# A change to a kernel

A Trainium2 kernel in raw Bass. Each change is traced through the code before it is run; then its result is given, and at the end why.

## The inputs

From the reference program:

~~~python
D_MODEL = 2048
BATCH = 1
SEQ = 256
DEPTH = 1
DEC_BATCH = 8
DEC_SEQ = 1
PAST_LEN = 256
PAGE_SIZE = 128
N_META = 16
SB_HEADS = 16
SB_HEAD_DIM = 64
D_ATTN = SB_HEADS * SB_HEAD_DIM
SB_SCALE = SB_HEAD_DIM ** -0.5
SB_BIAS_INIT = -7.0
Q_BLOCK = 128
D_CONV = D_MODEL // 2
CONV_WIDTH = 31
PEER_HEADS = 8
PEER_N_KEYS = 128
PEER_N_EXPERTS = PEER_N_KEYS * PEER_N_KEYS
PEER_QUERY_DIM = 256
PEER_HALF = PEER_QUERY_DIM // 2
PEER_TOPK = 16
PEER_TOKEN_CHUNK = 128
IN_COLS = 3 * D_ATTN + 2 * D_CONV + 2 * D_MODEL
SPLITS = (D_ATTN, 2 * D_ATTN, 3 * D_ATTN, 3 * D_ATTN + 2 * D_CONV, 3 * D_ATTN + 2 * D_CONV + D_MODEL)
RMS_EPS = 1e-6
LN_EPS = 1e-5
kernel_name = "hybrid_stickbreak_conformer_peer_step"
_drawn_inputs = setup_inputs
def setup_inputs(seed: int = 0) -> dict:
    key = jax.random.key(seed)
    ks = jax.random.split(key, 24)
    n_pages = PAST_LEN // PAGE_SIZE
    n_used = DEC_BATCH * n_pages
    n_pool = n_used + (n_used + 3) // 4
    f32 = jnp.float32
    def nrm(k, shape, scale):
        return jax.random.normal(k, shape, f32) * scale
    page_table = jax.random.permutation(ks[0], n_pool)[:n_used].reshape(DEC_BATCH, n_pages).astype(jnp.int32)
    return {
        'x_prompt': nrm(ks[1], (BATCH, SEQ, D_MODEL), 1.0),
        'x_sample': nrm(ks[2], (DEC_BATCH, DEC_SEQ, D_MODEL), 1.0),
        'cache_k': nrm(ks[3], (DEPTH, n_pool, PAGE_SIZE, SB_HEADS, SB_HEAD_DIM), 1.0),
        'cache_v': nrm(ks[4], (DEPTH, n_pool, PAGE_SIZE, SB_HEADS, SB_HEAD_DIM), 1.0),
        'state_conv': nrm(ks[5], (DEPTH, DEC_BATCH, CONV_WIDTH - 1, D_CONV), 0.5),
        'page_table': page_table,
        'meta_tokens': nrm(ks[6], (N_META, D_MODEL), 1.0),
        'norm_mix_g': 1.0 + nrm(ks[7], (DEPTH, D_MODEL), 0.02),
        'w_in': nrm(ks[8], (DEPTH, D_MODEL, IN_COLS), D_MODEL ** -0.5),
        'sb_bias': SB_BIAS_INIT + nrm(ks[22], (DEPTH, SB_HEADS), 0.1),
        'w_dw': nrm(ks[9], (DEPTH, CONV_WIDTH, D_CONV), CONV_WIDTH ** -0.5),
        'b_dw': nrm(ks[10], (DEPTH, D_CONV), 0.02),
        'conv_ln_g': 1.0 + nrm(ks[11], (DEPTH, D_CONV), 0.02),
        'conv_ln_b': nrm(ks[12], (DEPTH, D_CONV), 0.02),
        'w_branch_attn': nrm(ks[13], (DEPTH, D_ATTN, D_MODEL), D_ATTN ** -0.5),
        'w_branch_conv': nrm(ks[14], (DEPTH, D_CONV, D_MODEL), D_CONV ** -0.5),
        'w_out': nrm(ks[15], (DEPTH, D_MODEL, D_MODEL), D_MODEL ** -0.5),
        'norm_ffn_g': 1.0 + nrm(ks[16], (DEPTH, D_MODEL), 0.02),
        'w_query': nrm(ks[17], (DEPTH, D_MODEL, PEER_HEADS * PEER_QUERY_DIM), D_MODEL ** -0.5),
        'sub_keys': nrm(ks[18], (DEPTH, 2, PEER_N_KEYS, PEER_HALF), PEER_HALF ** -0.5),
        'expert_u': nrm(ks[19], (DEPTH, PEER_N_EXPERTS, D_MODEL), D_MODEL ** -0.5),
        'expert_v': nrm(ks[20], (DEPTH, PEER_N_EXPERTS, D_MODEL), 0.5 * PEER_HEADS ** -0.5),
        'norm_final_g': 1.0 + nrm(ks[21], (D_MODEL,), 0.02),
    }
def setup_inputs(seed=0):
    import zlib
    import numpy as np
    out = dict(_drawn_inputs(seed))
    spreads = {}
    factors = {'cache_k': 3.058,
     'cache_v': 2.873,
     'sb_bias': 8.0,
     'b_dw': 3.749,
     'conv_ln_g': 4.952,
     'conv_ln_b': 5.439,
     'w_branch_attn': 2.854,
     'norm_ffn_g': 4.301,
     'norm_final_g': 2.759}
    for name, (base, spread) in spreads.items():
        noise = np.random.default_rng([zlib.crc32(name.encode()), seed]).standard_normal(out[name].shape)
        drawn = base * np.exp(spread * noise) if base else spread * noise
        out[name] = __import__('jax').numpy.asarray(drawn.astype(out[name].dtype))
    for name, factor in factors.items():
        out[name] = (out[name] * factor).astype(out[name].dtype)
    return out
~~~

## The kernel

This version passes the check below. Parts that the changes do not touch are left out, as marked.

~~~python
from contextlib import ExitStack
import concourse.bass as bass
from concourse import mybir
F32 = mybir.dt.float32
F32R = mybir.dt.float32r
U32 = mybir.dt.uint32
I32 = mybir.dt.int32
ACT = mybir.ActivationFunctionType
ALU = mybir.AluOpType
AX_X = mybir.AxisListType.X
P = 128
D = 2048
KD = D // P
SEQ, DEC, META = 256, 8, 16
LIVE = SEQ + DEC
NT = LIVE + META
HEADS, HD = 16, 64
DA = HEADS * HD
KA = DA // P
DC = 1024
KC = DC // P
# ... lines 22 to 32 left out
PAIR_Q, PAIR_V, PAIR_GLU, PAIR_IN = 4, 12, 20, T_IN // 2
# ... lines 34 to 54 left out
def program(nc, ctx, weights, xT, gains, u_tiles, expert_v, v_rows, cache_k, cache_v, stateT, page_table, sb_bias,
# ... lines 56 to 69 left out
    ones = place("ones", at["ident"], [P, P])
    iota = place("iota", at["ones"], [P, P])
# ... lines 72 to 82 left out
    dw = place("dw", at["pen"], [P, KC, TAPS])
    cvec = place("cvec", at["dw"], [P, 3, KC])
# ... lines 85 to 102 left out
    yc = place("yc", at["x"], [P, KC, LIVE])
    attn = place("attn", at["yc"], [P, KA, LIVE])
    qkv = place("qkv", at["attn"], [P, 3 * KA, NT])
# ... lines 106 to 112 left out
    cv = place("cv", at["h_lo"], [P, KC, PADC + META + SEQ])
    st = place("st", at["cv"], [P, KC * DEC * PADC + PADC])
    sg = place("sg", at["st"], [P, NT])
    stp = place("stp", at["sg"], [P, DEC, PADC])
    stn = place("stn", at["stp"], [P, KC, DEC])
# ... lines 118 to 135 left out
    kvbd = place("kvbd", at["sp_hi"], [P, 2 * KA, GH * META])
# ... lines 137 to 155 left out
    QK = at["attn"]
    at_p = [place("at_hi", QK, [P, KA, LIVE], F32R), place("at_lo", QK + 8448, [P, KA, LIVE], F32R)]
    cv_p = [place("cv_hi", QK + 16896, [P, KC, LIVE], F32R), place("cv_lo", QK + 25344, [P, KC, LIVE], F32R)]
# ... lines 159 to 162 left out
    acc2 = place("acc2", at["work2"], [P, LIVE])
    rstd2 = place("rstd2", at["acc2"], [P, LIVE])
# ... lines 165 to 213 left out
    ps = ctx.enter_context(nc.psum_tensor("ps", [P, 8, 512], F32))
# ... lines 215 to 247 left out
    def split_lo(dve, q0, k):
        dve.wait_ge(hi_done, q0 + k + 2 * RAW + 1)
        dve.wait_ge(mm_done, q0 + k + 1)
        nc.vector.tensor_tensor(lo[k % SPLIT][:], raw_quarter(k), hi[k % SPLIT][:].bitcast(F32),
                                ALU.subtract).then_inc(lo_done, 1)
# ... lines 253 to 286 left out
    CALL = (None, 0, KC, KC + KD)
# ... lines 288 to 294 left out
    def pe_sum(pe, total, call, tiles, n):
        pe.wait_ge(sq_used, call + tiles)
        pe.matmul(ps[:, 7, 0:n], ones[:], total[:, 0:n], start=True, stop=True).then_inc(sum_ready, 1)
# ... lines 298 to 319 left out
    def norm_lo_part(dve, parts, slots, s, j, count, n):
        dve.wait_ge(norm_hi, count + 1)
        nc.vector.tensor_tensor(parts[1][:, j, 0:n], slots[:, s, 0:n], parts[0][:, j, 0:n].bitcast(F32),
                                ALU.subtract).then_inc(norm_lo, 1)
# ... lines 324 to 342 left out
    bd_made, bd_ready, at_hi, at_lo = sem("bd_made"), sem("bd_ready"), sem("at_hi"), sem("at_lo")
# ... lines 344 to 350 left out
    NG = HEADS // GH
    NP = DEC * PAGES
    NORM_AT = [1, 2, 3, 4, 5, 7, 8, 9, 10, 11, 13, 14, 15, 16, 17, 18]
    LATER = 3
    def norm_at(step):
        return NORM_AT.index(step) if step in NORM_AT else None
    GATE_TILES = 2 * (PAIR_IN - PAIR_GLU)
    ZERO_N = 2 * NK // GATE_TILES
    PAIR_K = PAIR_Q + 1
    PAIR_SOFT = PAIR_K + DEC
    PAIR_PAGES = PAIR_SOFT + 2
    Z_AFTER = [-1, 7, 15, 23]
    T_AFTER = [4, 12, 20, 28]
    O_AFTER = [6, 14, 22, 30]
    EARLY = 5
    tap_order = []
    for c in range(KC - 1):
        fresh = [(c, 0)] + [(c, k) for k in range(1, EARLY + 1)]
        older = [(c - 1, k) for k in range(EARLY + 1, 2 * EARLY + 1)] if c else []
        both = [fresh.pop(0)]
        while fresh or older:
            both += ([older.pop(0)] if older else []) + ([fresh.pop(0)] if fresh else [])
        tap_order.append(both)
    tap_order.append([(KC - 1, 0)])
    tap_at = {t: n for n, t in enumerate(t for part in tap_order for t in part)}
    rest = []
    for j in range(KC):
        left = [k for k in range(1, TAPS) if (j, k) not in tap_at]
        rest += [((m + 0.5) / len(left), j, k) for m, k in enumerate(left)]
    rest = [(j, k) for _, j, k in sorted(rest)]
# ... lines 381 to 387 stand in the diff
    def slot(i):
        return 2 * (i % 2) + i // 2
    def main_of(t, i):
        return t[:, 256 * slot(i):256 * slot(i) + 256]
    def last_of(t, i):
        return t[:, 1024 + P * slot(i):1024 + P * slot(i) + P]
    def main_bank(i):
        return ps[:, 2 + i % 2, 256 * (i // 2):256 * (i // 2) + 256]
    def last_bank(i):
        return ps[:, 4 + 2 * (i % 2), P * (i // 2):P * (i // 2) + P]
    def taps_of(t):
        ends = [min(TAPS_LEFT, sum(TAPS_IN[:n])) for n in (t, t + 1)]
        return range(*ends)
    with nc.Block() as block:
        @block.sync
        def _(sp):
            def first_quarter(n):
                s, r = n // 2, n % 2
                sp.dma_start(raw[:, s, QT * r:QT * r + QT].rearrange("p a b -> p (a b)"),
                             a_halves[s][:, QT * P * r:QT * P * (r + 1)]).then_inc(raw_in[s][r], 16)
            sp.dma_start(gain[:], gains).then_inc(gain_in, 16)
            for c in range(4):
                sp.dma_start(x[:, QT * c:QT * c + QT], xT[:, QT * c:QT * c + QT]).then_inc(x_in[c], 16)
                first_quarter(c)
            for n in range(4, 2 * RAW):
                first_quarter(n)
            for t, src in ((dw, w_dwT), (cvec, conv_vecs), (bias, sb_bias), (pages, page_table)):
                sp.dma_start(t[:], src).then_inc(vec_in, 16)
            sp.dma_start(st[:, 0:KC * DEC * PADC], stateT.rearrange("p j b t -> p (j b t)")).then_inc(vec_in, 16)
            def stream(first, last):
# ... lines 418 to 423 left out
            sp.dma_start(kvT.rearrange("(j p) t -> p j t", p=P), qkv[:, KA:3 * KA, :]).then_inc(kv_done, 16)
            stream(PAIR_V + 2, PAIR_GLU + 2)
            sp.wait_ge(conv_done, 3 * KC)
# ... lines 427 to 429 left out
            sp.dma_start(conv_s.rearrange("p j b t -> p (j b t)"), st[:, 1:KC * DEC * PADC + 1]).then_inc(kv_done, 16)
# ... lines 431 to 433 left out
        def _(pool):
            pool.sem_inc(tile_free[0], 1)
            pool.sem_inc(tile_free[1], 1)
            nc.gpsimd.memset(ones[:], 1.0).then_inc(fill0, 1)
# ... lines 438 to 445 left out
            for j in range(KC):
                nc.gpsimd.memset(cv[:, j, 0:PADC], 0.0).then_inc(const_ready, 1)
            pool.wait_ge(const_ready, 5 + KC)
# ... lines 449 to 472 left out
            pool.wait_ge(const_ready, 10 + KC)
# ... lines 474 to 503 left out
            for r in range(2):
                for odd in range(2):
                    c = 2 * META * odd + META * r
                    pool.wait_ge(bd_ready, 4 + 2 * r + odd)
                    nc.gpsimd.tensor_copy(
                        kvbd[HD * r:HD * r + HD].rearrange("p (j o) c -> p j o c", o=2)[:, :, odd, c:c + META],
                        qkv[HD * r:HD * r + HD, KA:3 * KA].rearrange("p (j o) t -> p j o t", o=2)[:, :, odd, LIVE:NT])\
# ... lines 511 to 516 left out
            nc.gpsimd.tensor_copy(st[:, PADC:PADC + KC * DEC * PADC].rearrange("p (q t) -> p q t", t=PADC)[:, :, 0],
                                  stn[:].rearrange("p j b -> p (j b)")).then_inc(st_new, 1)
        @block.scalar
        def _(act):
# ... lines 521 to 542 left out
            def hi_one(t, r):
                split_hi(act, 8 * (PAIR_GLU + t // 2), 4 * (t % 2) + AHEAD + r)
# ... lines 545 to 553 left out
            def gate_tile(t):
                for r in range(4):
                    hi_one(t, r)
# ... lines 557 to 592 left out
            for i in range(PAIR_V, PAIR_GLU):
# ... lines 594 to 600 left out
                for r in range(4):
# ... lines 602 to 608 left out
                    if i == PAIR_PAGES and r == 0:
# ... lines 610 to 617 left out
            for g in range(NG):
                t = Z_AFTER[g] + 1
                hi_one(t, 0)
                keep_z(g)
                hi_one(t, 1)
                abs_z(g)
                for r in (2, 3):
                    hi_one(t, r)
                hi_one(t + 1, 0)
                out(t)
                exp_z(g)
                for r in (1, 2, 3):
                    hi_one(t + 1, r)
                hi_one(t + 2, 0)
                out(t + 1)
                ln_z(g)
                for r in (1, 2, 3):
                    hi_one(t + 2, r)
                out(t + 2)
                hi_one(t + 3, 0)
                hi_one(t + 3, 1)
                act.wait_ge(sp_ready, 2 * (g + 1))
                nc.scalar.copy(sp_hi[:], e[:]).then_inc(sp_parts, 1)
                hi_one(t + 3, 2)
                hi_one(t + 3, 3)
                out(t + 3)
                for r in range(4):
                    hi_one(t + 4, r)
                    if r == 1:
                        act.wait_ge(vt_ready, g + 1)
                        nc.scalar.copy(vn[:].rearrange("p a j n -> p (a j n)"), ps[:, 5, :]).then_inc(vn_ready, 1)
                out(t + 4)
                hi_one(t + 5, 0)
                exp_t(g)
                for r in (1, 2, 3):
                    hi_one(t + 5, r)
                out(t + 5)
                if g == NG - 1:
                    act.wait_ge(z_ready, 2 * NG)
                    act.wait_ge(last_ready, 2 * NG)
                    act.wait_ge(zm_ready, NG)
                    act.wait_ge(o_done, 3)
# ... lines 660 to 670 stand in the diff
            pe.sem_inc(o_done, 1)
            pe.sem_inc(mm_done, SPLIT)
            pe.wait_ge(fill0, 3)
            for _ in range(5):
                pe.matmul(ps[:, 6, :].rearrange("p (a b) -> p a b", a=4), ones[:], spread(ones[:], 1, 4),
                          start=True, stop=True)
            pe_tile_follow(pe, 0, 0, h2, LIVE, raw_h_lo, 0)
            pe_tile(pe, 0, 1, h2, LIVE)
            for r in range(4):
                quarter_products(pe, 8, r, ps[:, 2, 0:LIVE], h2, QT * r, LIVE, r == 0, r == 3)
                if r == LATER - 1:
                    pe.wait_ge(x_sum, 3)
                    for j in range(QT):
                        m = pe.matmul(ps[:, 7, 0:NT], ones[:], sqs[:, j, :], start=j == 0, stop=j == QT - 1)
                    m.then_inc(sum_ready, 1)
            pe_tile(pe, 1, 1, h2, LIVE, 3)
            pe_pairs(pe, 2, PAIR_Q, h2, LIVE)
            pe.wait_ge(tile_free[0], PAIR_Q + 1)
            pe_tile_follow(pe, PAIR_Q, 0, h, NT, norm_lo, 0)
            pe.wait_ge(tile_free[1], PAIR_Q + 1)
            pe.wait_ge(const_ready, 10 + KC)
            for j in range(KA):
                m = pe.transpose(ps[0:DEC, 2 + j // 4, P * (j % 4):P * (j % 4) + P], qkv[:, j, SEQ:LIVE], ident[:])
            m.then_inc(q_tr, 1)
            pe_tile(pe, PAIR_Q, 1, h, NT)
            pe_pairs(pe, PAIR_Q + 1, PAIR_V, h, NT)
            def gate_tile(t):
                pe.wait_ge(tile_free[t % 2], PAIR_GLU + t // 2 + 1)
                pe_tile(pe, PAIR_GLU + t // 2, t % 2, h, LIVE)
            def head(g, i):
                r, j = HD * (i % 2), 2 * g + i // 2
                return qkv[r:r + HD, j], qkv[r:r + HD, KA + j]
            def values(g):
                pe.wait_ge(o_done, g + 1)
                for blk in range(2):
                    for j in range(2):
                        m = pe.transpose(ps[:, 5, P * (2 * blk + j):P * (2 * blk + j) + P], qkv[:, 2 * KA + 2 * g + j, P * blk:P * blk + P],
                                         ident[:])
                m.then_inc(vt_ready, 1)
                for j in range(2):
                    pe.transpose(ps[0:GH * META, 7, ZM + P * j:ZM + P * j + P], kvbd[:, KA + 2 * g + j, :],
# ... lines 712 to 760 left out
                              stop=False, skip_group_check=True)
                    for r in range(2):
                        i = 2 * j + r
                        o = ps[HD * r:HD * r + HD, 6, 256 * j:256 * j + 256]
                        pe.matmul(o, vn[:, 0, j, HD * r:HD * r + HD], main_of(e, i), start=False,
                                  stop=False, skip_group_check=True)
                        m = pe.matmul(o[:, P:256], vn[:, 1, j, HD * r:HD * r + HD], last_of(e, i),
                                      start=False, stop=True, skip_group_check=True)
                m.then_inc(o_ready, 1)
            def suffix_decode():
                pe.wait_ge(d_vec, 2)
                pe.matmul(ps[:, 6, 0:256], neg_tri[:], sd[:], start=True, stop=False)
                pe.matmul(ps[:, 6, 0:256].rearrange("p (b g h) -> p b g h", b=DEC, g=PAGES)[:, :, 0, :], neg_ones[:],
                          sd[:, :, 1, :], start=False, stop=True).then_inc(d_pe, 1)
            def page_outputs(q):
                for s in range(4):
                    pe.wait_ge(page_in[s], 16 * (4 + q + 1))
                for half in range(2):
                    for s in range(4):
                        m = pe.matmul(ps[32 * s:32 * s + 32, 2 + 2 * (q // 2) + half, :], epad[:, 4 * q + s, :],
                                      ring[:, s, 512 * half:512 * half + 512], start=q % 2 == 0, stop=q % 2 == 1)
                        if half:
                            m.then_inc(page_used, 1)
            def pick_heads(S):
                pe.wait_ge(vm_ready, S + 1)
                for j in range(KA):
                    m = pe.matmul(ps[:, 6, 8 * j + 4 * S:8 * j + 4 * S + 4], vm[S][:, P * j:P * j + P],
                                  sel[:].rearrange("p c w -> p (c w)"), start=True, stop=True)
                m.then_inc(dec_out, 1)
            for i in range(PAIR_V, PAIR_GLU):
# ... lines 791 to 802 stand in the diff
            pe.wait_ge(bd_ready, 8)
            values(0)
            scores(0)
            for t in range(GATE_TILES):
                gate_tile(t)
                if t in T_AFTER:
                    suffix_sums(T_AFTER.index(t))
                if t in O_AFTER:
                    if t == O_AFTER[0]:
                        pe.wait_ge(d_vec, 3)
                    outputs(O_AFTER.index(t))
                if t in Z_AFTER:
                    values(Z_AFTER.index(t))
                    scores(Z_AFTER.index(t))
        @block.vector
        def _(dve):
            dve.sem_inc(lo_done, 2 * RAW)
            dve.sem_inc(glu_done, 1)
            dve.wait_ge(gain_in, 16)
            for c in range(4):
                dve.wait_ge(x_in[c], 16)
                for j in range(QT * c, QT * c + QT):
                    dve.wait_ge(raw_h_hi, j + 1)
                    nc.vector.scalar_tensor_tensor(out=h2[1][:, j, :], in0=x[:, j, 0:LIVE], scalar=gain[:, 0, j:j + 1],
                                                   in1=h2[0][:, j, :].bitcast(F32), op0=ALU.mult,
                                                   op1=ALU.subtract).then_inc(raw_h_lo, 1)
                if c < AHEAD:
                    split_lo(dve, 0, c)
            def q_out(t):
                tile_done(dve, t // 2, t % 2)
# ... lines 833 to 882 left out
            dve.wait_ge(const_ready, 10 + KC)
# ... lines 884 to 935 left out
            dve.wait_ge(const_ready, 10 + KC)
            for i in range(PAIR_K, PAIR_GLU):
                b = i - PAIR_K
                for k in range(8):
                    split_lo(dve, 8 * i, AHEAD + k)
                    if b < DEC and k % 4 == 3:
                        page_products(b, k // 4)
                    last = 2 * b + k // 4 - 1
                    if 0 <= last < NP and k % 4 == 1:
                        page_sums(last // PAGES, last % PAGES)
                    if i == PAIR_SOFT and k == 2:
                        dve.wait_ge(zd_done, NP)
                        vchain(nc.vector.tensor_tensor(zd[:], zd[:], spread(spread(bias[:], 1, PAGES), 1, DEC),
                                                       ALU.add))
                        vwait(dve)
                        nc.vector.tensor_scalar(sd[:], zd[:], 0.0, None, ALU.max).then_inc(d_vec, 1)
                    if i == PAIR_SOFT + 1 and k == 0:
                        dve.wait_ge(d_act, 3)
                        dve.wait_ge(d_vec, 1)
                        nc.vector.tensor_tensor(sd[:], sd[:], ed[:], ALU.add).then_inc(d_vec, 1)
                    if i == PAIR_SOFT + 1 and k == 4:
                        dve.wait_ge(bd_ready, 4)
                        nc.vector.tensor_copy(neg_tri_r[:], neg_tri[:])
                        nc.vector.tensor_copy(neg_ones_r[:], neg_ones[:])
                        nc.vector.tensor_copy(selb_r[:], selb[:])
                        nc.vector.tensor_copy(tri16_r[:], tri16[:])
                        vchain(nc.vector.tensor_tensor(bm4[:], bias[0:GH * META].rearrange("p (g i) -> p g i", i=GH),
                                                       spread(m16[:], 1, NG), ALU.mult))
                        vwait(dve)
                        vchain(nc.vector.tensor_reduce(bm[:], bm4[:], AX_X, ALU.add))
                    if i == PAIR_PAGES and k == 1:
                        dve.wait_ge(d_pe, 1)
                        nc.vector.tensor_tensor(zd[:].rearrange("p b g h -> p (b g h)"), ps[:, 6, 0:256],
# ... lines 969 to 975 stand in the diff
                            early_tap(j, tp)
                if i >= PAIR_V:
                    glu_out(i - PAIR_V)
            def lo_one(t, r):
                split_lo(dve, 8 * (PAIR_GLU + t // 2), 4 * (t % 2) + AHEAD + r)
            def tap_tile(t):
                taps = taps_of(t)
                for r in range(4):
                    lo_one(t, r)
                    for o in taps[len(taps) * r // 4:len(taps) * (r + 1) // 4]:
                        one_tap(o)
            def state_conv(js):
                for j in js:
                    old = st[:, DEC * PADC * j:DEC * PADC * (j + 1)].rearrange("p (b t) -> p b t", t=PADC)
                    vchain(nc.vector.tensor_tensor(stp[:], old, spread(dw[:, j, 0:PADC], 1, DEC), ALU.mult))
                    vwait(dve)
                    vchain(nc.vector.tensor_reduce(yc[:, j, SEQ:LIVE], stp[:], AX_X, ALU.add))
                    vwait(dve)
            def state_newest():
                dve.sem_inc(st_free, 1)
                for j in range(KC):
                    vchain(nc.vector.scalar_tensor_tensor(out=yc[:, j, SEQ:LIVE], in0=stn[:, j, :],
                                                          scalar=dw[:, j, PADC:TAPS], in1=yc[:, j, SEQ:LIVE],
                                                          op0=ALU.mult, op1=ALU.add))
                vwait(dve)
                vchain(nc.vector.tensor_tensor(yc[:, :, SEQ:LIVE], yc[:, :, SEQ:LIVE], spread(cvec[:, 0, :], 2, DEC),
                                               ALU.add))
            def keep_values(g):
                dve.wait_ge(zm_ready, g + 1)
                nc.vector.tensor_scalar(z[0:GH * META, ZW:], ps[0:GH * META, 7, 0:ZM], bm[:, g:g + 1], None,
# ... lines 1006 to 1018 left out
            def softplus_lo(g, part_of):
                dve.wait_ge(sp_parts, 3 * g + 1)
                cols = ZCOLS[part_of]
                nc.vector.tensor_tensor(sp_lo[:, cols], e[:, cols], sp_hi[:, cols].bitcast(F32),
                                        ALU.subtract).then_inc(sp_parts, 1)
            def add_sums(g):
                zh = z[:, 0:ZW].rearrange("p (i c) -> p i c", i=3)
                dve.wait_ge(t_ready, g + 1)
                nc.vector.tensor_tensor(zh, ps[:, 2:5, :], zh, ALU.add).then_inc(t_added, 1)
                dve.wait_ge(tm_ready, g + 1)
                nc.vector.tensor_tensor(z[0:GH * META, ZW:], ps[0:GH * META, 7, 0:ZM], z[0:GH * META, ZW:],
                                        ALU.add).then_inc(t_added, 1)
            def keep_outputs(g):
                dve.wait_ge(o_ready, g + 1)
                nc.vector.tensor_copy(attn[:, 2 * g:2 * g + 2, 0:SEQ],
                                      ps[:, 6, :].rearrange("p (j t) -> p j t", j=2)).then_inc(o_done, 1)
            first_tap(KC - 1)
            dve.wait_ge(dec_out, 2)
            nc.vector.tensor_copy(attn[:, :, SEQ:LIVE], ps[:, 6, 0:KA * DEC].rearrange("p (j b) -> p j b", j=KA))\
                .then_inc(d_vec, 1)
            for t in range(GATE_TILES):
                taps = list(taps_of(t))
                if t - 1 in T_AFTER:
                    g = T_AFTER.index(t - 1)
                    lo_one(t, 0)
                    for o in taps[0:2]:
                        one_tap(o)
                    add_sums(g)
                    for r in (1, 2, 3):
                        lo_one(t, r)
                        for o in taps[2 * r:2 * r + 2]:
                            one_tap(o)
                elif t - 1 in Z_AFTER or t - 1 in O_AFTER:
                    lo_one(t, 0)
                    for o in taps[0:3]:
# ... lines 1054 to 1059 stand in the diff
                        mask_z(g)
                    lo_one(t, 1)
                    for o in taps[3:4]:
                        one_tap(o)
                    lo_one(t, 2)
                    for o in taps[4:len(taps) // 2 + 2]:
                        one_tap(o)
# ... lines 1067 to 1081 stand in the diff
                elif t - 4 in Z_AFTER:
# ... lines 1083 to 1089 stand in the diff
                else:
                    tap_tile(t)
                if t in STATE_AT:
                    state_conv([STATE_AT.index(t)])
                if t == STATE_AT[-1] + 4:
                    state_newest()
                if t == GATE_TILES - 3:
                    dve.wait_ge(at_hi, 1)
                    nc.vector.tensor_tensor(at_p[1][:, 0:KA // 2], attn[:, 0:KA // 2],
                                            at_p[0][:, 0:KA // 2].bitcast(F32), ALU.subtract).then_inc(at_lo, 1)
    cv_hi, cv_lo = sem("cv_hi"), sem("cv_lo")
    sig_done, x_back = sem("sig_done"), sem("x_back")
    mean_step, mu_ready, cen_done, nrm_done = sem("mean_step"), sem("mu_ready"), sem("cen_done"), sem("nrm_done")
    silu_done, t1_done, mixed_done, mx_hi = sem("silu_done"), sem("t1_done"), sem("mixed_done"), sem("mx_hi")
    mx_lo, x2_done, spill_done, acc_zero = sem("mx_lo"), sem("x2_done"), sem("spill_done"), sem("acc_zero")
    raw2_hi, raw2_lo, pool_go = sem("raw2_hi"), sem("raw2_lo"), sem("pool_go")
    sk_in, sc_ready, sc_done, dec_query = sem("sk_in"), sem("sc_ready"), sem("sc_done"), sem("dec_query")
    dec_scored = sem("dec_scored")
    half_scores = sem("half_scores")
    PAIR_CV = PAIR_IN + 4
    SIG = 4
    def mid_sync(sp):
        sp.dma_start(x[:], xT).then_inc(x_back, 16)
        def stream(first, last):
            with sp.Fori(first, last) as i:
                for s in range(RAW):
                    load_half(sp, 4 * i + s, s, a_halves[4 * i + s])
        stream(PAIR_IN + 1, PAIR_BR + 1)
        sp.wait_ge(at_lo, 2)
        sp.dma_start(skT, sub_keysT).then_inc(sk_in, 16)
        stream(PAIR_BR + 1, PAIR_OUT + 1)
        sp.wait_ge(x2_done, KD)
        sp.dma_start(x2_dram, x[:, :, 0:LIVE]).then_inc(spill_done, 16)
        stream(PAIR_OUT + 1, PAIR_QRY)
        for s in range(RAW):
            load_half(sp, 4 * PAIR_QRY + s, s, u_tiles[s])
        sp.wait_ge(spill_done, 16)
    def mid_gpsimd(pool):
        for j in range(1, KC):
            if j >= 2:
                pool.wait_ge(mean_step, j - 1)
            nc.gpsimd.tensor_tensor(acc2[:], yc[:, 0, :] if j == 1 else acc2[:], yc[:, j, :],
                                    ALU.add).then_inc(mean_step, 1)
        pool.wait_ge(mu_ready, 1)
        for j in range(1, KC):
            pool_sum(pool, acc2, work2, j, CALL[1], LIVE)
        pool.wait_ge(sum_ready, 2)
        nc.gpsimd.memset(acc2[:], 0.0).then_inc(acc_zero, 1)
        pool.wait_ge(acc_zero, 1)
        with pool.Fori(0, KD // 2) as i:
            for b in range(2):
                pool.wait_ge(sq_ready, CALL[2] + 2 * i + b + 1)
                pool.wait_ge(sq_used, CALL[2] + 2 * i + b)
                pool.sem_inc(pool_go, 1)
                nc.gpsimd.tensor_tensor(acc2[:], acc2[:], work2[:, b, :], ALU.add).then_inc(sq_used, 1)
    def mid_scalar(act):
        def sigmoid(q):
            t = slice(SIG * q, SIG * (q + 1))
            nc.scalar.activation(gates[:, t, :], gates[:, t, :], ACT.Sigmoid).then_inc(sig_done, 1)
        sigmoid(0)
        for m in range(32):
# ... lines 1151 to 1173 stand in the diff
            for b in range(2):
                four(split_hi, act, i, b)
                n = 2 * (i - PAIR_CV) + b
                act.wait_ge(mixed_done, n + 1)
                nc.scalar.copy(mx[0][:, bass.ds(2 * n, 2), :], gates[:, bass.ds(2 * n, 2), :]).then_inc(mx_hi, 1)
        with act.Fori(PAIR_BR, PAIR_OUT) as i:
            for b in range(2):
                four(split_hi, act, i, b)
                t = 2 * (i - PAIR_BR) + b
                act.wait_ge(x2_done, t + 1)
                act.sem_inc(act_go, 1)
                nc.scalar.activation(raw2[0][:, t, :], x[:, t, 0:LIVE], ACT.Copy, scale=gain[:, 1, bass.ds(t, 1)])\
                    .then_inc(raw2_hi, 1)
                act.wait_ge(sq_used, CALL[2] + t - 1)
                act.sem_inc(act_go, 1)
                nc.scalar.square(work2[:, b, :], x[:, t, 0:LIVE]).then_inc(sq_ready, 1)
        nc.scalar.activation(root2[:, 0:2], eps[:], ACT.Abs_reciprocal_sqrt)
        four(split_hi, act, PAIR_OUT, 0)
        split_hi(act, 8 * PAIR_OUT, 4 + AHEAD)
        act_root(act, root2, 3, D, 0, LIVE)
        for k in range(1, 4):
            split_hi(act, 8 * PAIR_OUT, 4 + AHEAD + k)
            if k < 3:
                norm_hi_part(act, h2, work2, k - 1, k - 1, CALL_N + k - 1, LIVE)
        with act.Fori(PAIR_OUT + 1, PAIR_QRY) as i:
            for b in range(2):
                j = 2 * (i - PAIR_OUT) + b
                for k in range(4):
                    split_hi(act, 8 * i, 4 * b + AHEAD + k)
# ... lines 1203 to 1224 stand in the diff
                pe.wait_ge(tile_free[b], i + 1)
                branch_tile(i, b, cv_p)
        pe.wait_ge(tile_free[0], PAIR_BR + 1)
        pe_tile_follow(pe, PAIR_BR, 0, mx, LIVE, mx_lo, 0)
        pe.wait_ge(tile_free[1], PAIR_BR + 1)
        pe_tile(pe, PAIR_BR, 1, mx, LIVE)
        pe_pairs(pe, PAIR_BR + 1, PAIR_OUT, mx, LIVE)
        def scores(i, b):
            pe.wait_ge(tile_free[b], i + 2)
            pe.wait_ge(sc_done, 2 * (i - PAIR_OUT) + b + 1)
            for t in range(RT):
                m = pe.matmul(ps[:, 2 + b, P * t:P * t + P], qry[:, b, P * t:P * t + P], skT[:, b, :],
                              start=True, stop=True)
            m.then_inc(sc_ready, 1)
        pe.wait_ge(sk_in, 16)
        pe.wait_ge(tile_free[0], PAIR_OUT + 1)
        pe_tile_follow(pe, PAIR_OUT, 0, raw2, LIVE, raw2_lo, 0)
        pe_sum(pe, acc2, CALL[2], KD, LIVE)
        def query_tile(i, b, at=3):
            pe.wait_ge(tile_free[b], i + 1)
            for r in range(4):
                if r == at:
                    scores(i if b else i - 1, 1 - b)
                quarter_products(pe, 8 * i, 4 * b + r, ps[:, b, 0:LIVE], raw2, QT * r, LIVE, r == 0, r == 3)
        query_tile(PAIR_OUT, 1, None)
        scores(PAIR_OUT, 0)
        with pe.Fori(PAIR_OUT + 1, PAIR_QRY) as i:
            for b in range(2):
                query_tile(i, b)
        pe.wait_ge(norm_lo, CALL_N + KD)
        pe.wait_ge(tile_free[0], PAIR_QRY + 1)
        for r in range(4):
            if r == 2:
                scores(PAIR_QRY - 1, 1)
            quarter_products(pe, 8 * PAIR_QRY, r, ps[:, 0, 0:LIVE], h2, QT * r, LIVE, r == 0, r == 3)
        pe.wait_ge(dec_query, 2 * PH)
        for q in range(2):
            m = pe.matmul(ps[0:PH * DEC, 4, NK * q:NK * q + NK], qdec[:, q].rearrange("p h t -> p (h t)"),
                          skT[:, q, :], start=True, stop=True)
        m.then_inc(dec_scored, 1)
    def mid_vector(dve):
# ... lines 1266 to 1286 stand in the diff
                b = n % 2
                tile_done(dve, PAIR_IN + n // 2, b)
                dve.wait_ge(sig_done, 2 * n // SIG + 1)
                nc.vector.tensor_tensor(gates[:, 2 * n:2 * n + 2, :], gates[:, 2 * n:2 * n + 2, :],
                                        ps[:, 2 * b:2 * b + 2, 0:LIVE], ALU.mult).then_inc(tile_free[b], 1)
        dve.wait_ge(sig_done, 2 * KD // SIG)
        dve.wait_ge(tile_free[0], PAIR_CV + 1)
        dve.wait_ge(tile_free[1], PAIR_CV + 1)
        with dve.Fori(PAIR_CV, PAIR_BR) as i:
            for b in range(2):
                four(split_lo, dve, i, b)
                n = 2 * (i - PAIR_CV) + b
                tile_done(dve, i, b)
                nc.vector.tensor_tensor(t2[:], gates[:, bass.ds(2 * n + KD, 2), :], ps[:, 2 * b:2 * b + 2, 0:LIVE],
                                        ALU.mult).then_inc(t1_done, 1)
                dve.wait_ge(t1_done, n + 1)
                nc.vector.tensor_tensor(gates[:, bass.ds(2 * n, 2), :], gates[:, bass.ds(2 * n, 2), :], t2[:],
                                        ALU.add).then_inc(mixed_done, 1)
                dve.sem_inc(tile_free[b], 1)
                dve.wait_ge(mx_hi, n + 1)
                nc.vector.tensor_tensor(mx[1][:, bass.ds(2 * n, 2), :], gates[:, bass.ds(2 * n, 2), :],
                                        mx[0][:, bass.ds(2 * n, 2), :].bitcast(F32), ALU.subtract)\
                    .then_inc(mx_lo, 2)
        dve.wait_ge(x_back, 16)
        with dve.Fori(PAIR_BR, PAIR_OUT) as i:
            for b in range(2):
                four(split_lo, dve, i, b)
                t = 2 * (i - PAIR_BR) + b
                tile_done(dve, i, b)
                nc.vector.tensor_tensor(x[:, t, 0:LIVE], x[:, t, 0:LIVE], ps[:, b, 0:LIVE], ALU.add)\
# ... lines 1317 to 1321 left out
                nc.vector.scalar_tensor_tensor(out=raw2[1][:, t, :], in0=x[:, t, 0:LIVE],
                                               scalar=gain[:, 1, bass.ds(t, 1)],
                                               in1=raw2[0][:, t, :].bitcast(F32), op0=ALU.mult,
                                               op1=ALU.subtract).then_inc(raw2_lo, 1)
# ... lines 1326 to 1415 left out
    def halves(eng, w_part, split, between, after_pass):
# ... lines 1417 to 1423 left out
        for p in range(2):
# ... lines 1425 to 1439 left out
            for i in range(LATE, NK // 8):
                for k in range(8):
                    if p == 0 or i < NK // 8 - 1 or k < 6:
                        half(p, i, k)
                    elif k == 6:
# ... lines 1445 to 1449 left out
    def experts_sync(sp):
# ... lines 1451 to 1471 left out
        for hd in range(PH):
            at_h, at_k = slice(DEC * hd, DEC * hd + DEC), slice(PK * hd, PK * hd + PK)
# ... lines 1474 to 1477 left out
        for g, n in enumerate(GROUPS):
            rows_of = slice(G_FIRST[g], G_FIRST[g] + n)
# ... lines 1480 to 1649 left out
    def experts_vector(dve):
# ... lines 1651 to 1661 left out
        def top16(rows, tiles, scores, out, q0, base):
# ... lines 1663 to 1682 left out
            ts = slice(0, tiles)
# ... lines 1684 to 1721 left out
        def weights_of(b):
            tiles, heads = TT if b == 0 else RT, slice(BATCH * b, BATCH * b + BATCH)
            return chosen[:, 2, 0:tiles, heads], sums[:, 0, 0:tiles, heads], sums[:, 1, 0:tiles, heads]
        def soft_first(b):
# ... lines 1726 to 1728 left out
            nc.vector.tensor_tensor(w, w, spread(top, 3, PK), ALU.subtract).then_inc(soft, 1)
# ... lines 1730 to 1737 left out
        def cells_of(b):
            heads = slice(BATCH * b, BATCH * b + BATCH)
# ... lines 1740 to 1765 left out
        top16(slice(0, DROWS), 1, shd, lambda q: chosen[0:DROWS, q, 2:3, 0:1, :], q0, 0)
# ... lines 1767 to 1770 left out
        for hd in range(PH):
# ... lines 1772 to 1780 left out
            top16(slice(0, P), RT, sh, lambda q: chosen[:, q, 0:RT, hd:hd + 1, :], q0, base)
# ... lines 1782 to 1815 left out
        def w_part(c, p, i, k):
# ... lines 1817 to 1819 left out
            nc.vector.tensor_tensor(parts[:, :, 1], W[:, chunk(i, k), :], parts[:, :, 0].bitcast(F32),
                                    ALU.subtract).then_inc(wlo_done, 2)
# ... lines 1822 to 1826 left out
        def weigh_rows(g):
            rows_of = slice(G_FIRST[g], G_FIRST[g] + GROUPS[g])
# ... lines 1829 to 1832 left out
        def between(p, i, k):
# ... lines 1834 to 1847 left out
            elif p == 0 and weighed_groups[0] and k % 2 == 0:
# ... lines 1849 to 1863 left out
            if p == 1 and static and i == LATE + 1 and k % 4 == 0:
                dve.wait_ge(fin_sq, HALF)
                t = slice(LIVE // 2 * (k // 4), LIVE // 2 * (k // 4 + 1))
# ... lines 1867 to 1929 left out
    def experts_tensor(pe):
# ... lines 1931 to 1972 left out
        pe.matmul(ps[:, bank(0), 0:LIVE], ones[:], total[:], start=True, stop=False)
        for j in range(HALF):
            pe.wait_ge(fin_sq, HALF + j // 2 + 1)
            m = pe.matmul(ps[:, bank(0), 0:LIVE], ones[:], half_sum[:, j, :], start=False, stop=j == HALF - 1)
# ... lines 1977 to 1998 left out
def build(nc, arrays):
# ... lines 2000 to 2004 left out
    outs = {"yT": (P, KD, LIVE), "kvT": (2 * DA, NT), "conv_p": (DC, TAPS - 1), "conv_s": (P, KC, DEC, TAPS - 1)}
# ... lines 2006 to 2011 left out
def kernel(**inputs):
# ... lines 2013 to 2024 left out
    order = list(range(3 * KA))
    for c in range(KC):
        order += [3 * KA + KC + c, 3 * KA + c]
    order += list(range(3 * KA + 2 * KC, T_IN))
# ... lines 2029 to 2058 left out
~~~

## The check

Each version is built for the chip and then run in the instruction-level simulator with its race detector on. The run must end, and the outputs must be finite and agree with the reference within bounds. A version can fail by a data race, a semaphore race, a deadlock, NaN or inf, wrong values, a read of memory that it has not written, or a refusal by the build. The simulator fills memory that was never written with NaN and refuses most reads of bytes that still belong to an earlier tile.

## Change 1, to the kernel above

~~~diff
--- before.py
+++ after.py
@@ -381,7 +381,7 @@
     TAPS_DONE = len(tap_at)
     tap_at.update({t: TAPS_DONE + n for n, t in enumerate(rest)})
     TAPS_LEFT = len(rest)
-    TAPS_IN = 3 * [7, 6, 6, 4, 4, 4, 6, 7] + [8, 8, 7, 5, 4, 4, 6, 2]
+    TAPS_IN = 3 * [7, 6, 4, 3, 6, 4, 7, 7] + [8, 8, 4, 4, 7, 5, 6, 2]
     STATE_AT = [1, 4, 6, 9, 12, 14, 17, 20]
     assert sum(TAPS_IN) >= TAPS_LEFT and len(STATE_AT) == KC
     ZCOLS = [slice(0, (ZW + ZM) // 2), slice((ZW + ZM) // 2, ZW + ZM)]
@@ -660,11 +660,11 @@
                     act.wait_ge(d_vec, 3)
                     nc.scalar.copy(at_p[0][:, 0:KA // 2], attn[:, 0:KA // 2]).then_inc(at_hi, 1)
                 gate_tile(t + 6)
-                for r in range(4):
-                    hi_one(t + 7, r)
                 if g == NG - 1:
                     act.wait_ge(o_done, NG + 1)
                     nc.scalar.copy(at_p[0][:, KA // 2:KA], attn[:, KA // 2:KA]).then_inc(at_hi, 1)
+                for r in range(4):
+                    hi_one(t + 7, r)
                 out(t + 7)
         @block.tensor
         def _(pe):
@@ -791,12 +791,13 @@
                 for b in range(2):
                     pe.wait_ge(tile_free[b], i + 1)
                     pe_tile(pe, i, b, h, NT)
+                    if b == 0 and PAIR_PAGES + 2 <= i < PAIR_PAGES + 5:
+                        page_outputs(i - PAIR_PAGES - 1)
                 if i == PAIR_PAGES - 1:
                     suffix_decode()
                 if i == PAIR_PAGES:
                     pe.wait_ge(d_act, 5)
-                if PAIR_PAGES <= i < PAIR_PAGES + 4:
-                    page_outputs(i - PAIR_PAGES)
+                    page_outputs(0)
             pe.wait_ge(pick_done, 4)
             for S in range(2):
                 pick_heads(S)
@@ -969,7 +970,7 @@
                                                 zd[:].rearrange("p b g h -> p (b g h)"), ALU.add).then_inc(d_vec2, 1)
                     if i == PAIR_PAGES + 3 and k == 1:
                         page_heads(0)
-                    if i == PAIR_PAGES + 4 and k == 3:
+                    if i == PAIR_PAGES + 4 and k == 7:
                         page_heads(1)
                     if i > PAIR_V:
                         for j, tp in tap_order[i - 1 - PAIR_V][2 * k:2 * k + 2]:
@@ -1054,6 +1055,10 @@
                         one_tap(o)
                     if t - 1 in O_AFTER:
                         keep_outputs(O_AFTER.index(t - 1))
+                    if t == GATE_TILES - 1:
+                        dve.wait_ge(at_hi, 2)
+                        nc.vector.tensor_tensor(at_p[1][:, KA // 2:KA], attn[:, KA // 2:KA],
+                                                at_p[0][:, KA // 2:KA].bitcast(F32), ALU.subtract).then_inc(at_lo, 1)
                     if t - 1 in Z_AFTER:
                         g = Z_AFTER.index(t - 1)
                         keep_values(g)
@@ -1067,15 +1072,11 @@
                     lo_one(t, 3)
                     for o in taps[len(taps) // 2 + 2:]:
                         one_tap(o)
-                    if t == GATE_TILES - 1:
-                        dve.wait_ge(at_hi, 2)
-                        nc.vector.tensor_tensor(at_p[1][:, KA // 2:KA], attn[:, KA // 2:KA],
-                                                at_p[0][:, KA // 2:KA].bitcast(F32), ALU.subtract).then_inc(at_lo, 1)
                 elif t - 3 in Z_AFTER:
                     g = Z_AFTER.index(t - 3)
                     for r in range(4):
                         lo_one(t, r)
-                        for o in taps[2 * r:2 * r + 2]:
+                        for o in taps[r:r + 1]:
                             one_tap(o)
                         if r in (1, 2):
                             softplus(g, r - 1)
@@ -1083,7 +1084,7 @@
                     g = Z_AFTER.index(t - 4)
                     for r in range(4):
                         lo_one(t, r)
-                        for o in taps[2 * r:2 * r + 2]:
+                        for o in taps[r:r + 1]:
                             one_tap(o)
                         if r in (1, 2):
                             softplus_lo(g, r - 1)
@@ -1151,23 +1152,23 @@
             split_hi(act, 8 * (PAIR_IN + m // 8), m % 8 + AHEAD)
             if m in (0, 1):
                 sigmoid(1 + m)
-            if 4 <= m < 8:
-                for j in (2 * (m - 4), 2 * (m - 4) + 1):
+            if 5 <= m < 9:
+                for j in (2 * (m - 5), 2 * (m - 5) + 1):
                     act.wait_ge(cen_done, j + 1)
                     if j >= 4:
                         act.wait_ge(sq_used, CALL[1] + j - 3)
                     nc.scalar.square(work2[:, j % 4, :], yc[:, j, :]).then_inc(sq_ready, 1)
-            if m == 12:
+            if m == 13:
                 act_root(act, root2, 2, DC, 1, LIVE)
-            if 13 <= m < 18:
-                sigmoid(3 + m - 13)
-            if 18 <= m < 22:
-                for j in (2 * (m - 18), 2 * (m - 18) + 1):
+            if 14 <= m < 19:
+                sigmoid(3 + m - 14)
+            if 19 <= m < 23:
+                for j in (2 * (m - 19), 2 * (m - 19) + 1):
                     act.wait_ge(nrm_done, j + 1)
                     nc.scalar.activation(yc[:, j, :], yc[:, j, :], ACT.Silu, bias=cvec[:, 2, j:j + 1],
                                          scale=cvec[:, 1, j:j + 1]).then_inc(silu_done, 1)
-            if m in (23, 25):
-                js = slice(KC // 2 * ((m - 23) // 2), KC // 2 * ((m - 23) // 2 + 1))
+            if m in (24, 26):
+                js = slice(KC // 2 * ((m - 24) // 2), KC // 2 * ((m - 24) // 2 + 1))
                 act.wait_ge(silu_done, KC)
                 nc.scalar.copy(cv_p[0][:, js], yc[:, js]).then_inc(cv_hi, 1)
         with act.Fori(PAIR_CV, PAIR_BR) as i:
@@ -1203,22 +1204,27 @@
                     if k == 0:
                         norm_hi_part(act, h2, work2, b, j, CALL_N + j, LIVE)
     def mid_tensor(pe):
-        def branch_tile(i, b, rhs):
+        def branch_tile(i, b, rhs, behind_first=None):
             for r in range(4):
                 quarter_products(pe, 8 * i, 4 * b + r, ps[:, 2 * b + r // 2, 0:LIVE], rhs,
                                  QT * (r % 2), LIVE, r % 2 == 0, r % 2 == 1)
+                if r == 0 and behind_first:
+                    behind_first()
+        def mean_sum():
+            pe.wait_ge(mean_step, KC - 1)
+            pe.matmul(ps[:, 6, 0:LIVE], ones[:], acc2[:], start=True, stop=True).then_inc(mu_ready, 1)
         for n in range(8):
             i, b = PAIR_IN + n // 2, n % 2
             pe.wait_ge(tile_free[b], i + 1)
             if n == 0:
                 pe.wait_ge(at_lo, 2)
                 branch_tile(i, b, at_p)
-                pe.wait_ge(mean_step, KC - 1)
-                pe.matmul(ps[:, 6, 0:LIVE], ones[:], acc2[:], start=True, stop=True).then_inc(mu_ready, 1)
+            elif n == 1:
+                branch_tile(i, b, at_p, mean_sum)
+            elif n == 3:
+                branch_tile(i, b, at_p, lambda: pe_sum(pe, acc2, CALL[1], KC, LIVE))
             else:
                 branch_tile(i, b, at_p)
-            if n == 2:
-                pe_sum(pe, acc2, CALL[1], KC, LIVE)
         pe.wait_ge(cv_lo, 2)
         with pe.Fori(PAIR_CV, PAIR_BR) as i:
             for b in range(2):
@@ -1266,21 +1272,21 @@
         for m in range(32):
             n = m // 4
             split_lo(dve, 8 * (PAIR_IN + m // 8), m % 8 + AHEAD)
-            if m == 4:
+            if m == 5:
                 dve.wait_ge(mu_ready, 1)
-            if 4 <= m < 8:
-                for j in (2 * (m - 4), 2 * (m - 4) + 1):
+            if 5 <= m < 9:
+                for j in (2 * (m - 5), 2 * (m - 5) + 1):
                     nc.vector.scalar_tensor_tensor(out=yc[:, j, :], in0=ps[:, 6, 0:LIVE], scalar=-1.0 / DC,
                                                    in1=yc[:, j, :], op0=ALU.mult, op1=ALU.add)\
                         .then_inc(cen_done, 1)
-            if m == 13:
+            if m == 14:
                 dve_rstd(dve, LIVE, root2, rstd2, tmp2, 2, DC, 1)
-            if 14 <= m < 18:
-                for j in (2 * (m - 14), 2 * (m - 14) + 1):
+            if 15 <= m < 19:
+                for j in (2 * (m - 15), 2 * (m - 15) + 1):
                     nc.vector.tensor_tensor(yc[:, j, :], yc[:, j, :], rstd2[:], ALU.mult).then_inc(nrm_done, 1)
-            if m in (24, 26):
-                js = slice(KC // 2 * ((m - 24) // 2), KC // 2 * ((m - 24) // 2 + 1))
-                dve.wait_ge(cv_hi, (m - 24) // 2 + 1)
+            if m in (25, 27):
+                js = slice(KC // 2 * ((m - 25) // 2), KC // 2 * ((m - 25) // 2 + 1))
+                dve.wait_ge(cv_hi, (m - 25) // 2 + 1)
                 nc.vector.tensor_tensor(cv_p[1][:, js], yc[:, js], cv_p[0][:, js].bitcast(F32),
                                         ALU.subtract).then_inc(cv_lo, 1)
             if m % 4 == 3:
~~~

### Trace

**Step 1. Diff in order.**
- TAPS_IN: conv taps per gate tile are redistributed.
- Scalar, last group: the `at_p[0]` second-half copy and its `o_done` wait move above `hi_one(t + 7, r)`.
- Tensor: `page_outputs` 1..3 move to pairs PAIR_PAGES+2..+4, behind tile b=0 (banks 2..5, `page_in`, `page_used`).
- Vector: `page_heads(1)` moves from k=3 to k=7.
- Vector, t=31: the `at_p[1]` second-half subtract moves up behind `keep_outputs` (`at_hi`, `at_lo`).
- Vector, tiles 2 and 3 of each eight: the tap slices become `[r:r+1]`.
- Mid scalar: squares, root, sigmoids, Silu and cv copies come one m later.
- Mid tensor: the mean sum goes behind quarter 0 of n=1, and `pe_sum` behind quarter 0 of n=3 (banks 6, 7).
- Mid vector: centring, rstd, normalising and cv_lo come one m later.

**Step 2. Is any tap dropped?**
TAPS is 31 and KC is 8, so there are 240 taps with k≥1. Early ones: 7·5 fresh plus 6·5 older = 65, which leaves 175. The new rows each sum to 44, so the total is 176 and the assert holds.
- t=0: 7 taps, slices 0:3, 3:4, 4:5, 5: cover all.
- t=2: 4 taps with `[r:r+1]` cover 4. t=3: 3 taps, the slice at r=3 is empty. t=27: 4, covered.
- t=5: 4 taps by 0:2 and 2:4. t=29: 5 taps by 0:2, 2:4, 4:6.
- t=24: 8 taps, 0:3, 3:4, 4:6, 6:. t=31: ends are 174..175, one tap, in 0:3.
- The others use `tap_tile`, which partitions any length.

Every tap runs once and in the same sequence. The body of `one_tap` is left out.

**Step 3. The moved scalar copy.**
T_IN = 9216/128 = 72, so PAIR_IN is 36 and GATE_TILES is 2·16 = 32. Z_AFTER has four entries, NG is 4. For g=3, t = 23+1 = 24. The scalar queue's new tail is:
`gate_tile(30)`; `act.wait_ge(o_done, NG + 1)`, which is ≥5; the copy with `at_hi` +1; then `hi_one(31, 0..3)`; `out(31)`.

Who brings `o_done` to 5? `pe.sem_inc(o_done, 1)` gives 1, and each `keep_outputs(g)` gives 1 through `.then_inc(o_done, 1)`. Five therefore needs `keep_outputs(3)`. The vector code calls it when t-1 = 30 is in O_AFTER, so in tile 31.

**Step 4. Vector queue in tile 31.**
t=31: 30 is not in T_AFTER; it is in O_AFTER, so the second branch runs:
`lo_one(t, 0)`; `for o in taps[0:3]`; then `keep_outputs(O_AFTER.index(t - 1))`.
So `lo_one(31, 0)` stands before `keep_outputs(3)` on the same queue. VectorE's queue is strict FIFO in the Trainium skill's TensorE page, so a blocked wait there holds what follows.

**Step 5. What does `lo_one(31, 0)` wait for?**
It is `split_lo(dve, 8 * (PAIR_GLU + 15), 4 + AHEAD + 0)`. That begins with `dve.wait_ge(hi_done, q0 + k + 2 * RAW + 1)`, and then reads `hi[k % SPLIT]`. The scalar producer of the same quarter is `hi_one(31, 0)`, `split_hi(act, 8 * (PAIR_GLU + t // 2), 4 * (t % 2) + AHEAD + r)`, with identical q0 and k.

Could `hi_done` already be that high? The body of `split_hi` and the starting credit are left out. The threshold has the form "quarters 0..k are done, plus 2·RAW", which matches the vector side's own credit, `dve.sem_inc(lo_done, 2 * RAW)`. The subtraction reads the hi part of exactly quarter k, so a larger credit would let it read a buffer not yet written, and the base version would not hold up under a race detector. With one increment per quarter, scalar progress through `hi_one(30, 3)` gives a value one short of what `lo_one(31, 0)` needs. No other engine calls `split_hi` in the printed lines.

**Step 6. Closing the cycle.**
- Scalar stands at `o_done >= 5` with value 4, before `hi_one(31, 0)`.
- Vector stands at `hi_done` for quarter `4 + AHEAD` of the last gate pair, before `keep_outputs(3)`.
- Tensor can complete `gate_tile(30)` and `outputs(3)`, raising `o_ready`, but that does not raise `o_done`.

Before the change the four `hi_one(31, r)` came ahead of the wait, so vector got past `lo_one(31, 0)`, ran `keep_outputs(3)` and released scalar. The first-half copy is harmless: it waits for `o_done` ≥3, reached by `keep_outputs(1)` in tile 15. The cycle depends on no timing.

**Step 7. The moved `at_lo` subtract.**
It follows `keep_outputs(3)` and waits `at_hi` ≥2, supplied by the scalar copy. On its own that order is consistent, but it is never reached. Its bytes, QK+12672 to QK+16896, lie over K tiles 11..15 of `qkv` (1120 bytes each); V tiles start at 17920. The last scores are after tile 23, before `o_ready` 4, so the reuse is ordered behind them.

**Step 8. Page outputs.**
PAIR_SOFT is 13, PAIR_PAGES is 15. q=0 runs at i=15 and q=1,2,3 at i=17,18,19 from `i - PAIR_PAGES - 1`. All four run, in order, before PAIR_GLU=20. q=0,1 use banks 2,3 with start then stop; q=2,3 use banks 4,5. `page_heads(0)` at i=18 follows q=1 at i=17; `page_heads(1)` at i=19, k=7 follows q=3 behind tile b=0 of i=19. The vector splits before k=7 cover that tile, so no cycle appears there. The body of `page_heads` and the page reload are left out.

**Step 9. Mid phase.**
`mean_sum` follows the product of quarter 4, and vector asks for `mu_ready` at m=5 after splits beyond quarter 4. `pe_sum` follows quarter 12, and scalar's root is at m=13, whose split precedes it. Squares end at m=8, so `sq_used` can reach its eight. `branch_tile` writes banks 0..3; the sums use 6 and 7, apart from it. Sigmoids 3..7 run at m=14..18; at m=15 vector needs `sig_done` 2, which sigmoids 0..2 already supply. Normalising at m=15..18 precedes Silu at m=19..22, and the cv copies at 24, 26 precede the subtracts at 25, 27. These shifts agree with each other.

**Step 10. Weighing.**
The taps, page outputs and mid shifts close. The scalar wait on `o_done` 5 ahead of `hi_one(31, 0)`, against `lo_one(31, 0)` ahead of `keep_outputs(3)`, is a two-engine cycle on every schedule, met before the mid phase. The unprinted initial credit of `hi_done` is a loose end, and the base version's correctness fixes it. The forecast is a deadlock near the last gate tile.

Verdict before the run: it deadlocks (chance of passing: 4 in 100).

### Result

The version deadlocked.

~~~text
DeadlockException: Deadlock detected!
simulate(): machine quiescent with 30 timeline(s) still parked — deadlock:
  core 0 I-1811: parked on SemWait { wait: SyncWait { sync_type: semaphore, id: 186, ant_name: Some("o_done"), wait_mode: sem_ge_imm, wait_value: Some(5), wait_reg: None }, receive_overhead_ns: 8 }
  core 0 I-5509: parked on SemWait { wait: SyncWait { sync_type: semaphore, id: 108, ant_name: Some("hi_done"), wait_mode: sem_ge_imm, wait_value: Some(296), wait_reg: None }, receive_overhead_ns: 29 }
  core 0 I-564: parked on SemWait { wait: SyncWait { sync_type: semaphore, id: 108, ant_name: Some("hi_done"), wait_mode: sem_ge_reg, wait_value: None, wait_reg: Some("SP_tmp_561") }, receive_overhead_ns: 0 }
[cut]
~~~

## Trying a fix

Steps 3 to 6 found it: scalar's `o_done` wait for 5 precedes `hi_one(31, 0)`, while `keep_outputs(3)` stands behind `lo_one(31, 0)`, likely the `hi_done` wait for 296. Only that first split must precede the copy, so the copy can stay early otherwise. The printed message is cut.

~~~diff
--- before.py
+++ after.py
@@ -661,8 +661,9 @@
                     nc.scalar.copy(at_p[0][:, 0:KA // 2], attn[:, 0:KA // 2]).then_inc(at_hi, 1)
                 gate_tile(t + 6)
+                hi_one(t + 7, 0)
                 if g == NG - 1:
                     act.wait_ge(o_done, NG + 1)
                     nc.scalar.copy(at_p[0][:, KA // 2:KA], attn[:, KA // 2:KA]).then_inc(at_hi, 1)
-                for r in range(4):
+                for r in (1, 2, 3):
                     hi_one(t + 7, r)
                 out(t + 7)
~~~

`hi_one(31, 0)` lets vector pass `lo_one(31, 0)`, run `keep_outputs(3)` and bring `o_done` to 5. The copy then gives `at_hi` 2 before vector asks for `hi_one(31, 1)`, so the moved subtract closes too. Each group still makes four splits in order, so counts hold. The risk is a second fault, hidden by the deadlock, in the shifted mid phase or in left-out page bodies; their printed orders agree. Chance of passing: 84 in 100.

The patched version passed the check.

The run confirms that the patch cures the cycle, though the patched version was not run on a chip. It adds no more order than needed and gives up only the copy's place ahead of one split, `hi_one(31, 0)`. The run does not prove the guess that ties the `hi_done` wait for 296 to `lo_one(31, 0)`, nor any other hunk alone. No second place shows the slip.

## Why change 1 failed

The deciding rule comes from the code: two in-order queues stop for good when each stands at a wait that only an increment held behind the other's wait can meet. Before the change all four `hi_one(t + 7, r)` stood ahead of the `o_done` wait, which protected `keep_outputs(3)`. A chip would hang too: the Trainium skill's TensorE page calls the ScalarE and VectorE queues strict FIFO. Not run on a chip.

The trace in hindsight. The forecast of a deadlock was right. Step 6 decided it, built on steps 3 to 5. One sentence of step 2 is false, without effect on the verdict: "The others use `tap_tile`". Tiles 7, 8, 15, 16 and 23 take the same branch as tile 0, with 7 taps each. Tiles 13 and 21 go as tile 5 does, and 10, 11, 18, 19 and 26 go as tiles 2 and 3 do. Their slices cover all their taps. Step 5 argued the starting credit of `hi_done` from left-out bodies; the printed 296 fits it if AHEAD + 2·RAW is 11, and both are left out. Steps 2 and 8 left the bodies of `one_tap`, `page_heads` and the page reload open. The failing run does not settle them, but the patched version keeps those hunks, the moved `at_lo` subtract and the mid-phase shifts, and passes the simulator.

To carry over. When a blocking wait moves earlier on one engine's queue, list the increments it now precedes, and check that the engine expected to satisfy it needs none of them before the instruction that signals.
